# A change to a kernel

A Trainium2 kernel in raw Bass. Each change is traced through the code before it is run; then its result is given, and at the end why.

## The inputs

From the reference program:

~~~python
D_MODEL = 1024
BATCH = 1
SEQ = 512
DEPTH = 1
CHUNK = 64
D_MIX = D_MODEL
LRU_WIDTH = D_MIX // 4
LRU_HEADS = 4
LRU_HEAD_DIM = LRU_WIDTH // LRU_HEADS
CONV_WIDTH = 4
LRU_C = 8.0
FOX_WIDTH = D_MIX // 2
FOX_HEAD_DIM = 64
FOX_HEADS = FOX_WIDTH // FOX_HEAD_DIM
Q_BLOCK = 128
RWKV_WIDTH = D_MIX - LRU_WIDTH - FOX_WIDTH
RWKV_HEAD_DIM = 64
RWKV_HEADS = RWKV_WIDTH // RWKV_HEAD_DIM
DECAY_RANK = 32
AAA_RANK = 32
GATE_RANK = 64
N_GROUPS = 4
EXPERTS_PER_GROUP = 4
N_EXPERTS = N_GROUPS * EXPERTS_PER_GROUP
TOP_K = 2
D_EXPERT = 256
NORM_EPS = 1e-6
GN_EPS = 64e-5
LRU_COLS = 2 * LRU_WIDTH
FOX_COLS = 3 * FOX_WIDTH + FOX_HEADS
RWKV_COLS = 3 * RWKV_WIDTH + DECAY_RANK + AAA_RANK + GATE_RANK
D_IN = LRU_COLS + FOX_COLS + RWKV_COLS
DEPTH_2 = 2
CHUNK_2 = 128
RET_HEADS = 4
RET_QK_DIM = 128
RET_V_DIM = 256
RET_QK_WIDTH = RET_HEADS * RET_QK_DIM
RET_V_WIDTH = RET_HEADS * RET_V_DIM
GMLP_GROUPS = 4
GMLP_WIDTH = D_MODEL
GMLP_GROUP_DIM = GMLP_WIDTH // GMLP_GROUPS
def setup_inputs(seed=0):
    out = dict(first_inputs(seed))
    for name, value in second_inputs(seed + 1).items():
        if name != "x":
            out[name + "_2"] = value
    return out
def setup_inputs(seed=0):
    import zlib
    import numpy as np
    out = dict(_drawn_inputs(seed))
    spreads = {}
    factors = {'lru_ba': 8.0,
     'lru_bx': 8.0,
     'lru_norm_g': 3.165,
     'fox_qnorm_g': 3.039,
     'fox_knorm_g': 4.147,
     'fox_norm_g': 3.015,
     'rwkv_w2': 8.0,
     'rwkv_a0': 3.407,
     'rwkv_kk': 4.609,
     'rwkv_ka': 3.477,
     'rwkv_ln_g': 5.893,
     'rwkv_ln_b': 8.0,
     'norm2_g': 3.059,
     'router_gb': 3.899,
     'router_eb': 5.293,
     'b_ada_2': 3.19,
     'norm1_2': 8.0,
     'norm2_2': 6.185,
     'bs_gmlp_2': 4.513,
     'vnorm_gmlp_2': 28.388,
     'b_pool_2': 51.645,
     'pool_scale_2': 3.768,
     'final_norm_2': 7.975}
    for name, (base, spread) in spreads.items():
        noise = np.random.default_rng([zlib.crc32(name.encode()), seed]).standard_normal(out[name].shape)
        drawn = base * np.exp(spread * noise) if base else spread * noise
        out[name] = __import__('jax').numpy.asarray(drawn.astype(out[name].dtype))
    for name, factor in factors.items():
        out[name] = (out[name] * factor).astype(out[name].dtype)
    return out
~~~

## The kernel

This version passes the check below. Parts that the changes do not touch are left out, as marked.

~~~python
from contextlib import ExitStack, contextmanager
import concourse.bass as bass
import numpy as np
from concourse import mybir
F32 = mybir.dt.float32
F32R = mybir.dt.float32r
I32 = mybir.dt.int32
ALU = mybir.AluOpType
ACT = mybir.ActivationFunctionType
AX = mybir.AxisListType
P = 128
TOK = 512
TB = TOK // P
D = 1024
KT = D // P
SLAB_COLS = 256
SLAB = KT * SLAB_COLS
EPS = 1e-6
GN_EPS = 64e-5
TINY = 1e-36
IN1_PAIRS, OUT1_PAIRS = 6, 2
GROUPS, PER_GROUP = 4, 4
# ... lines 23 to 26 left out
W_COLS = GROUPS * PER_GROUP + 1
# ... lines 28 to 41 left out
CH = 64
NCH = TOK // CH
HEADS = 4
# ... lines 45 to 54 left out
V1, V1_COLS = _places([
# ... lines 56 to 83 left out
    def __call__(self, ins, sem=None, value=None):
# ... lines 85 to 99 left out
def build(nc, t):
    with ExitStack() as whole:
        def sb(name, shape, dt=F32, ctx=whole):
            return ctx.enter_context(nc.sbuf_tensor("sb_" + name, shape, dt))
        def over(name, base, skip, shape, dt=F32):
            return nc.alloc_sbuf_tensor_at("sb_" + name, shape, dt, offset=nc.lookup_mloc(base).addr + 4 * skip)
        def sem(name):
            return whole.enter_context(nc.semaphore(name))
# ... lines 108 to 112 left out
        w_hi = [sb(f"w_hi{j}", [P, SLAB], F32R) for j in range(2)]
        w_lo = [sb(f"w_lo{j}", [P, SLAB], F32R) for j in range(2)]
        T = sb("T", [P, 4, TOK])
        ident = sb("ident", [P, P])
        ones = sb("ones", [P, P])
        vec = sb("vec", [P, 512])
        mod = vec[:, V1_COLS:V1_COLS + ADA_COLS]
        pd = [whole.enter_context(nc.psum_tensor(f"pd{i}", [P, TOK], F32)) for i in range(4)]
        px = [whole.enter_context(nc.psum_tensor(f"px{i}", [P, TOK], F32)) for i in range(4)]
# ... lines 122 to 124 left out
        slab_done = [sem(f"slab_done{j}") for j in range(2)]
# ... lines 126 to 143 left out
        y_val, y_hi_ready, y_ready = sem("y_val"), sem("y_hi_ready"), sem("y_ready")
# ... lines 145 to 147 left out
        def inner(eng, count, first=0):
# ... lines 149 to 155 left out
        def split_next(act, m, j):
            split(act, m + j, 1 - j)
# ... lines 158 to 180 left out
        def slab_starts(pe, m, j):
            pe.wait_ge(w_lo_ready[j], m + 1)
            if not isinstance(m, int) or m > 0:
                pe.wait_ge(slab_out[j], m)
        def slab_rows(pe, m, j, hi, lo, ready=None):
            slab_starts(pe, m, j)
            for k in range(KT):
                if ready is not None:
                    pe.wait_ge(ready[0], ready[1] + k + 1)
                slab_piece(pe, j, k, hi, lo)
        def slab_piece(pe, j, k, hi, lo, at=None):
            for f in range(2):
                cols = slice(k * SLAB_COLS + f * P, k * SLAB_COLS + f * P + P)
# ... lines 194 to 197 left out
            if k == KT - 1:
                last.then_inc(slab_done[j], 1)
# ... lines 200 to 210 left out
        def token_piece(pe, j, b, hi, lo):
            toks = slice(b * P, (b + 1) * P)
            for n in range(KT // 2):
                k, cols = KT // 2 * j + n, slice(n * TOK, (n + 1) * TOK)
# ... lines 215 to 217 left out
            if b == TB - 1:
                last.then_inc(slab_done[j], 1)
            elif j == 1 and b == 1:
                last.then_inc(token_half, 1)
        def norm_squares(act, sq, parts):
            for n in parts:
                act.activation(sq[:, 2 * n:2 * n + 2], xT[:, 2 * n:2 * n + 2], ACT.Square).then_inc(norm_sq, 1)
# ... lines 225 to 228 left out
        def norm_roots(act, u):
            act.wait_ge(norm_sum, u + 1)
            act.activation(T[:, 0, 0:TB], px[0][:, 0:TB], ACT.Sqrt, bias=EPS, scale=1.0 / D).then_inc(norm_root, 1)
        def norm_hi_part(act, u, sq, shift, slab_behind=None, slab_out_raised=None):
            for k in range(KT):
                if k == 4 and slab_behind is not None:
                    act.wait_ge(raw_loaded[0], 16 * slab_behind + 16)
                    act.wait_ge(slab_done[0], slab_behind)
# ... lines 237 to 271 left out
        def slabs_to_x(pe, m, hi, lo, ready, u, sq, added, raised=None):
# ... lines 273 to 275 left out
            for f in range(2):
                for k in range(KT):
                    cols = slice(k * SLAB_COLS + f * P, k * SLAB_COLS + f * P + P)
# ... lines 279 to 286 left out
                last.then_inc(slab_done[1] if f else half_done, 1)
# ... lines 288 to 325 left out
        def raise_scalar(act, tiles, into, gain):
            for k in tiles:
                act.activation(into[:, k], xT[:, k], ACT.Identity, scale=gain(k)).then_inc(ahead_hi, 1)
        def raise_vector(dve, e, tiles, hi, lo, gain):
            for k in tiles:
                dve.wait_ge(ahead_hi, 8 * e + k + 1)
                dve.scalar_tensor_tensor(lo[:, k], xT[:, k], gain(k), hi[:, k].bitcast(F32), ALU.mult,
                                         ALU.subtract).then_inc(ahead_lo, 1)
# ... lines 334 to 343 left out
        def shift_vector(dve, v, shift):
            v(dve.tensor_copy(shift_parts[:, :, 0], shift))
            dve.tensor_tensor(shift_parts[:, :, 1], shift, shift_parts[:, :, 0].bitcast(F32),
                              ALU.subtract).then_inc(shift_ready, 1)
        def shift_keep(dve, e):
            dve.wait_ge(shift_done, e + 1)
            dve.tensor_copy(shift_row[0:2, :], px[1][0:2, 0:SLAB_COLS]).then_inc(shift_kept, 1)
        def ahead_product(dve, v, m, e):
# ... lines 352 to 354 left out
            dve.wait_ge(slab_done[0], m + 1)
# ... lines 356 to 372 left out
        def slabs_to_x_scalar(act, m, sq, u, rotated=False):
# ... lines 374 to 383 left out
            act.copy(by_half(w_hi[1], 0), by_half(raw[1], 0)).then_inc(half_split, 1)
            act.wait_ge(half_out, u - 2)
            act.activation(sq[:, 6], xT[:, 6], ACT.Square).then_inc(half_sq, 1)
            act.preload_act_table(ACT.Sqrt)
            act.wait_ge(slab_out[1], m + 2)
            act.activation(sq[:, 7], xT[:, 7], ACT.Square).then_inc(norm_sq, 1)
            norm_roots(act, u)
            act.copy(by_half(w_hi[1], 1), by_half(raw[1], 1)).then_inc(w_hi_ready[1], 1)
        def slabs_raised_scalar(act, m, sq, u, rotated, raised, gain):
# ... lines 393 to 403 left out
            act.activation(sq[:, 6], xT[:, 6], ACT.Square).then_inc(half_sq, 1)
# ... lines 405 to 407 left out
            act.activation(sq[:, 7], xT[:, 7], ACT.Square).then_inc(norm_sq, 1)
# ... lines 409 to 423 left out
        def norm_vector(dve, v, u, sq, gain, shift=None, m=None):
# ... lines 425 to 428 left out
        def norm_scaled(dve, u, sq, gain, shift=None, v=None, m=None):
# ... lines 430 to 452 left out
        Y = sb("Y", [P, KT, TOK])
        stage = ExitStack()
        M = sb("M", [P, 36, TOK], ctx=stage)
# ... lines 456 to 467 left out
        v_tok = M[:, 32:34].rearrange("p a (b c) -> p (a b) c", b=2)
        k_tok = M[:, 34:36].rearrange("p a (b c) -> p (a b) c", b=2)
        b_tok = M[:, 2:4].rearrange("p a (b c) -> p (a b) c", b=2)
        OT = M[:, 28:30]
        X, XT = (Y[:, n:n + 2].rearrange("p a (t n) -> p (a t) n", t=2) for n in (0, 4))
        S_old, W_sb, U_sb = Y[:, 0, 0:256], Y[:, 0, 256:512], Y[:, 1, 0:256]
        S_bd = (Y[:, 1, 256:512], Y[:, 2, 0:256])
        d_end = small[:, 0:16].rearrange("p (a b) -> p a b", a=2)
        lru_x, lru_g, lb_sum = M[:, 0:2], M[:, 14:16], M[:, 30:32]
        gelu = lru_g
        xc, li, la = Y[:, 6:8], M[:, 18:20], M[:, 16:18]
        lr, lb = W[:, 2:4], W[:, 8:10]
        lh = lr
        lru_sqr = W[:, 4:6]
        ln_c, ln_v, ln_p = M[:, 32:34], M[:, 34:36], M[:, 10:12]
        q_raw = T[:, 0:4]
        v_att, k_att = xT[:, 0:4], xT[:, 4:8]
        o_tok, o_sq = [M[:, n] for n in (0, 1, 8, 9)], T[:, 2]
        qk_square, qk_rstd = Y[:, 2:4], Y[:, 6:8]
        fl_a, fl_b = M[0:8, 0], M[0:8, 1]
        probs, probsT = H[:, 12:16], M[:, 4:8]
        ada_first = [M[:, 12 + 2 * n:14 + 2 * n].rearrange("p a n -> p (a n)") for n in range(ADA_SLOTS)]
        c_row_first = M[:, 18:20].rearrange("p a n -> p (a n)")
        def qz(h):
            return H[:, h]
        def kz(h):
            return xT[:, 4 + h // 2] if h % 2 == 0 else W[:, 12 + h // 2]
        def spare_row(h):
            return slice(64, 65) if h % 2 == 0 else slice(0, 1)
# ... lines 497 to 526 left out
        ln_mean, ln_cen, ln_sq, ln_var, ln_root, y_rwkv = (stage_sem(n) for n in (
# ... lines 528 to 537 left out
        fox_sq, fox_root, fox_scaled, fox_turned, y_fox, fl_in = (stage_sem(n) for n in (
            "fox_sq", "fox_root", "fox_scaled", "fox_turned", "y_fox", "fl_in"))
        qk_norm, sc_inv, o_out, o_late = (stage_sem(n) for n in ("qk_norm", "sc_inv", "o_out", "o_late"))
        def out_there(eng, n):
            if n < LATE:
                eng.wait_ge(o_out, n + 1)
            else:
                eng.wait_ge(o_late, n - LATE + 1)
# ... lines 546 to 551 left out
        qz_ones = stage_sem("qz_ones")
        LAST_LEVEL = TB * (INVERSE_LEVELS - 1)
        UNITS = [(h, qb) for qb in (3, 2, 1, 0) for h in range(8)]
        BESIDE = 4
        LATE = 16
        QK_AT = (4, 8, 12, 16)
# ... lines 558 to 563 stand in the diff
        def _(sp):
            for n in range(4):
                sp.dma_start(xT[:, 2 * n:2 * n + 2], t["x"][:, 2 * n:2 * n + 2]).then_inc(x_loaded[n], 16)
            sp.dma_start(ones[:], t["ones"]).then_inc(vec_loaded, 16)
            sp.dma_start(ident[:], t["ident"]).then_inc(vec_loaded, 16)
            sp.dma_start(vec[:, 0:V1_COLS], t["vec1"]).then_inc(vec_loaded, 16)
# ... lines 570 to 603 left out
        def _(pool):
# ... lines 605 to 609 left out
            pool.wait_ge(slab_done[1], IN1_PAIRS)
# ... lines 611 to 619 left out
        def _(pe):
            pe.wait_ge(vec_loaded, 48)
            pe.wait_ge(squares_added, 4)
            token_sums(pe, M[:, 0], True, True).then_inc(norm_sum, 1)
# ... lines 624 to 844 left out
            pe.wait_ge(slab_out[0], IN1_PAIRS)
# ... lines 846 to 854 left out
            def seq_means():
                pe.wait_ge(seq_s_out, NCH + 1)
                pe.wait_ge(seq_o_out, NCH)
                for j in range(2):
                    pe.matmul((seq_wu, seq_so)[j][:], blk[:], OT[:, j], start=True, stop=True).then_inc(ln_mean, 1)
# ... lines 860 to 890 left out
            def scores(n):
# ... lines 892 to 896 left out
                if n == 0:
                    pe.wait_ge(slab_out[1], IN1_PAIRS)
# ... lines 899 to 905 left out
                pe.matmul(out[:, keys - P:keys], ident[:], maskneg, start=False, stop=True).then_inc(sc_done, 1)
# ... lines 907 to 926 left out
            def turn_block(i, bank):
                pe.wait_ge(fox_scaled, i + 1)
                for k in range(4):
                    last = pe.transpose(bank[:, k * P:(k + 1) * P], o_tok[i][:, k * P:(k + 1) * P], ident[:])
                last.then_inc(fox_turned, 1)
            for n in range(len(UNITS) + 3):
# ... lines 933 to 956 left out
                if n in (21, 24):
                    spread_ln((21, 24).index(n))
                if n in (26, 28):
                    i = (n - 26) // 2
                    pe.wait_ge(y_rwkv, i + 1)
                    turn_block(i, (seq_wu, seq_so)[i])
# ... lines 963 to 970 stand in the diff
            act.preload_act_table(ACT.Sqrt)
            for n in range(4):
                act.wait_ge(x_loaded[n], 16)
                norm_squares(act, M[:, 0:8], [n])
            split(act, 0, 0)
            norm_scalar(act, 0, M[:, 0:8], first=4)
# ... lines 977 to 979 left out
            def store(m, j, dst):
                act.wait_ge(slab_done[j], m + 1)
                for f in range(2):
                    last = act.copy(dst[:, f], pd[2 * j + f][:])
# ... lines 984 to 986 left out
            act.wait_ge(slab_done[0], 1)
            act.copy(A[:, 6], pd[0][:])
            act.wait_ge(fl_in, 1)
            act.activation(fl[0:8], pd[1][0:8], ACT.Identity,
                           bias=v1("fox_fb", rows=slice(0, 8))).then_inc(slab_out[0], 1)
# ... lines 992 to 994 left out
            act.copy(T[32:64, 3], A[32:64, 6]).then_inc(lora_in, 1)
            act.activation(T[64:128, 3], A[64:128, 6], ACT.Sigmoid).then_inc(lora_gate_in, 1)
            act.wait_ge(lora_w, 1)
            for j in range(2):
                act.activation(B_dec[:, j], px[j][:], ACT.Sigmoid, bias=v1("w0", j)).then_inc(dec_out, 1)
            act.wait_ge(lora_a, 1)
            for j in range(2):
                act.activation(B_a[:, j], px[2 + j][:], ACT.Sigmoid, bias=v1("a0", j)).then_inc(gate_a, 1)
# ... lines 1003 to 1005 left out
            for j in range(2):
                act.copy(g_out[:, j], px[j][:]).then_inc(gate_g, 1)
            for j in range(2):
                act.wait_ge(kk_raw, j + 1)
                act.activation(T[:, j], kk[:, j], ACT.Square).then_inc(kk_sq, 1)
            for j in range(2):
# ... lines 1012 to 1016 left out
                act.activation(QR[:, j, 0], b_s[:, j], ACT.Exp, scale=LOG_DECAY).then_inc(decays, 1)
            store(1, 0, A[:, 0:2])
            split(act, 2, 0)
            for j in range(2):
                act.wait_ge(kk_max, j + 1)
                act.activation(T[:, j], T[:, j], ACT.Ln).then_inc(kk_log, 1)
            for j in range(2):
                act.wait_ge(kk_log, j + 1)
                act.activation(T[:, j], T[:, j], ACT.Exp, scale=-0.5).then_inc(kk_root, 1)
# ... lines 1026 to 1039 left out
            def store_tokens(m, j):
                act.wait_ge(*((slab_done[1], m + 1) if j else (token_half, 1)))
# ... lines 1042 to 1044 left out
            def store_late(m, j, dst):
                act.wait_ge(slab_done[j], m + 1)
# ... lines 1047 to 1049 left out
            def store_gelu(m, j, dst):
                act.wait_ge(slab_done[j], m + 1)
# ... lines 1052 to 1062 left out
            def squares(p):
                if p >= 2:
                    act.wait_ge(qk_sum, p - 1)
                if p >= 4:
                    act.wait_ge(slab_out[p // 2 - 2], IN1_PAIRS - 1)
                act.activation(qk_square[:, p % 2], qk_tile(p), ACT.Square).then_inc(qk_sq, 1)
            def root_log(p):
# ... lines 1070 to 1072 left out
                act.activation(qk_rstd[:, p % 2], sum_bank[p % 2][:], ACT.Ln, bias=EPS,
                               scale=1.0 / 64).then_inc(qk_log, 1)
            def inverse_root(p):
                act.wait_ge(qk_log, p + 1)
                act.activation(qk_rstd[:, p % 2], qk_rstd[:, p % 2], ACT.Exp, scale=-0.5).then_inc(qk_scale, 1)
            for n in range(TB * INVERSE_LEVELS):
# ... lines 1079 to 1081 left out
                act.copy(YS[:, n % 2, 0:HEADS * CH], pd[n % 2][:, 0:HEADS * CH]).then_inc(ct_x_out, 1)
# ... lines 1083 to 1088 left out
                if n == 1:
# ... lines 1090 to 1095 left out
                    for j in range(2):
                        a(act.activation(soft[:, j:j + 1], small[:, 20 + j:21 + j], ACT.Identity,
                                         bias=small[:, 22 + j:23 + j]))
# ... lines 1099 to 1116 left out
            def gate(n):
                dst, bias = ((lr, "lru_ba"), (li, "lru_bx"))[n // 2]
                act.wait_ge(lru_gates, n + 1)
                act.activation(dst[:, n % 2], gate_bank[n][:], ACT.Sigmoid, bias=v1(bias, n % 2)).then_inc(lru_acts, 1)
            def heads(n):
# ... lines 1122 to 1124 left out
                act.copy(kz(2 * n + 1), k_att[:, n]).then_inc(qk_ready, 1)
            def lb_log(j):
                act.wait_ge(lru_b, j + 1)
                act.activation(lb_sum[:, j], lb[:, j], ACT.Ln, bias=1.0)
                act.activation(lb[:, j], lb[:, j], ACT.Ln, bias=TINY, scale=2.0).then_inc(lru_log, 1)
            def lb_root(j):
                act.wait_ge(lru_sqrt_in, j + 1)
                act.activation(lb[:, j], lb[:, j], ACT.Exp, scale=0.5).then_inc(lru_b, 1)
            def decay(j):
                act.wait_ge(lru_acts, 2)
                act.activation(la[:, j], lr[:, j], ACT.Exp, scale=small[:, 18 + j:19 + j])
                act.activation(lb[:, j], lr[:, j], ACT.Tanh, scale=small[:, 16 + j:17 + j]).then_inc(lru_b, 1)
# ... lines 1137 to 1148 left out
            def copy_turned(n):
                keys = (UNITS[n][1] + 1) * P
                act.wait_ge(sc_tr, n + 1)
                if n >= 4:
                    act.wait_ge(sc_pv, n - 3)
                act.copy(probsT[:, n % 4, 0:keys], turn_bank[n % 2][:, 0:keys]).then_inc(sc_tr_out, 1)
            def weighted_out(n):
                h, i = UNITS[n][0], n // 8
                if n < LATE:
                    act.wait_ge(sc_pv, n + 1)
# ... lines 1159 to 1165 stand in the diff
            def block_logs(i, count):
                act.wait_ge(fox_sq, i + count)
                act.activation(small[:, 48 + i:48 + i + count], small[:, 44 + i:44 + i + count], ACT.Ln, bias=EPS,
                               scale=1.0 / 512).then_inc(fox_log, 1)
            def block_inverses(i, count, logs):
                act.wait_ge(fox_log, logs)
                act.activation(small[:, 52 + i:52 + i + count], small[:, 48 + i:48 + i + count], ACT.Exp,
                               scale=-0.5).then_inc(fox_root, 1)
            for n in range(len(UNITS) + 4):
                if n < len(UNITS):
                    keys = (UNITS[n][1] + 1) * P
# ... lines 1177 to 1180 left out
                    act.activation(probs[:, n % 4, 0:keys], pd[n % 2][:, 0:keys], ACT.Exp,
                                   bias=small[:, 32 + n % 4:33 + n % 4],
                                   accum_out=small[:, 36 + n % 4:37 + n % 4]).then_inc(sc_exp, 1)
# ... lines 1184 to 1189 left out
                if n in (8, 9):
                    act.wait_ge(ln_cen, n - 7)
                    act.activation(ln_v[:, n - 8], ln_c[:, n - 8], ACT.Square).then_inc(ln_sq, 1)
# ... lines 1193 to 1202 left out
                if n in (12, 14):
                    j = (n - 12) // 2
                    act.wait_ge(lru_val, j + 1)
                    act.activation(lru_sqr[:, j], lh[:, j], ACT.Square).then_inc(lru_sq, 1)
                if n == 18:
                    act.wait_ge(sums_out, 1)
                    act.activation(small[:, 64:68], small[:, 64:68], ACT.Ln, bias=EPS, scale=1.0 / 256)
                    act.activation(small[:, 68:84], small[:, 68:84], ACT.Ln, bias=GN_EPS,
                                   scale=1.0 / CH).then_inc(sums_log, 1)
                if n == 19:
                    act.wait_ge(sums_log, 1)
                    act.activation(small[:, 64:84], small[:, 64:84], ACT.Exp, scale=-0.5).then_inc(ln_root, 1)
                if n == 20:
                    block_logs(0, 2)
                if n == 21:
                    block_inverses(0, 2, 1)
                if n == 24:
                    act.wait_ge(y_lru, 2)
                    split_next(act, IN1_PAIRS - 1, 1)
                if n == 28:
# ... lines 1223 to 1230 stand in the diff
            def ada_begin(n):
                    dve.wait_ge(ada_first_loaded[n % ADA_SLOTS], 16 * (n // ADA_SLOTS) + 16)
                    tile = ada_first[n % ADA_SLOTS]
                    dve.tensor_tensor_reduce(tile, tile, c_row_first, 1.0, 0.0, ALU.mult, ALU.add,
                                             mod[:, n:n + 1]).then_inc(ada_used, 1)
            sq = M[:, 0:8]
# ... lines 1237 to 1302 left out
            tiles = lambda ap: ap.rearrange("p (a b) -> p a b", a=HEADS)
# ... lines 1304 to 1332 left out
            def normalise(p):
                dve.wait_ge(qk_scale, p + 1)
                to, gain = (k_att[:, p], v1("fox_kn")) if p < 4 else (q_raw[:, p - 4], small[:, 30:31])
# ... lines 1336 to 1402 left out
            def chunk_s_out(c):
                dve.wait_ge(seq_s, c + 1)
                for j in range(2):
                    for u in range(2):
                        head, cols = slice(64 * u, 64 * u + 64), slice(j * P + 64 * u, j * P + 64 * u + 64)
# ... lines 1408 to 1412 left out
            dve.wait_ge(slab_out[0], IN1_PAIRS)
# ... lines 1414 to 1432 left out
            def ln_centre(j):
                dve.wait_ge(ln_mean, j + 1)
                v(dve.scalar_tensor_tensor(ln_c[:, j], (seq_wu, seq_so)[j][:], -1.0 / CH, OT[:, j], ALU.mult, ALU.add),
                  ln_cen, j + 1)
            def rwkv_out(j):
                dve.wait_ge(ln_spread, j + 1)
                v(dve.tensor_tensor(ln_p[:, j], ln_p[:, j], (seq_wu, seq_so)[j][:], ALU.mult))
                v(dve.tensor_tensor(Y[:, 6 + j], ln_p[:, j], bonus[:, j], ALU.add), y_rwkv, j + 1)
            def ln_scaled(j):
# ... lines 1442 to 1448 stand in the diff
                b = UNITS[8 * i][1]
                gain = vec[:, V1["fox_norm"]].unsqueeze(2).to_broadcast([P, 4, P])
                v(dve.tensor_tensor(Y[:, 2:6, b * P:(b + 1) * P], bank[:].rearrange("p (k n) -> p k n", k=4), gain,
                                    ALU.mult), y_fox, i + 1)
            def weighted_out(n):
                h, i = UNITS[n][0], n // 8
                dve.wait_ge(sc_pv, n + 1)
                dve.tensor_scalar(o_tok[i][:, h * CH:(h + 1) * CH], out_bank[n % 2][:, 0:CH],
                                  small[:, 40 + n % 4:41 + n % 4], None, ALU.mult).then_inc(o_late, 1)
            for n in range(len(UNITS) + 4):
                c = BESIDE + n
                if n < len(UNITS):
                    keys = (UNITS[n][1] + 1) * P
# ... lines 1462 to 1500 left out
                if n == 22:
                    dve.wait_ge(lru_spread, 1)
                    for j in range(2):
                        v(dve.scalar_tensor_tensor(Y[:, j], lh[:, j], v1("lru_norm", j), seq_so[:], ALU.mult,
                                                   ALU.mult), y_lru, j + 1)
                if n in (23, 26):
                    rwkv_out((23, 26).index(n))
                if n in (24, 25):
                    scale_block(n - 24)
                if n in (28, 30):
                    i = (n - 28) // 2
                    block_out(i, (seq_wu, seq_so)[i])
                if n == 31:
# ... lines 1514 to 1528 stand in the diff
        lay = sb("lay", [P, V2_COLS + ADA_COLS + 16])
        small2 = sb("small2", [P, 72])
        next_mod = sb("next_mod", [P, 16])
        shift_parts = sb("shift_parts", [P, KT, 2], F32R)
        shift_out = sb("shift_out", [P, 2])
        shift_row = sb("shift_row", [P, SLAB_COLS])
        V_tok = V[:].rearrange("p (b a) n -> p b (a n)", b=TB)
# ... lines 1536 to 1540 left out
        moe_raw = [raw[0][:], raw[1][:]] + [over(f"moe_raw{2 + n}", (y_hi, y_lo)[n // 2], (n % 2) * SLAB, [P, SLAB])[:]
# ... lines 1542 to 1553 left out
        hidT_hi = [over(f"hidT_hi{n}", T, TOK + 256 * n, [P, 256], F32R)[:] for n in range(2)]
        hidT_lo = [over(f"hidT_lo{n}", T, 2 * TOK + 256 * n, [P, 256], F32R)[:] for n in range(2)]
        x_hi, x_lo = (over(name, base, 0, [P, KT, TOK], F32R) for name, base in (("x_hi", V), ("x_lo", QK)))
# ... lines 1557 to 1561 left out
        ada_mid = [flat(tile) for tile in (QK[:, 0:2], QK[:, 2:4], O[:, 6:8], MG[:, 6:8])]
        c_row_mid = flat(O[:, 4:6])
        ada_late = [flat(V[:, 2 * n:2 * n + 2]) for n in range(ADA_RING)]
        c_row_late = flat(QK[:, 6:8])
        mod_part = small2[:, 8:8 + ADA_RING]
        cos, sin, decT, decq = MG[:, 0], MG[:, 1], MG[:, 2], MG[:, 3]
# ... lines 1568 to 1573 stand in the diff
        group_ready, group_sum, ranked_all, counted, pos_ready, place_ready = (sem(n) for n in (
            "group_ready", "group_sum", "ranked_all", "counted", "pos_ready", "place_ready"))
        table_ready, pos_turned, gathered, gath_out, comb_ready, weight_mm, weight_ready = (sem(n) for n in (
            "table_ready", "pos_turned", "gathered", "gath_out", "comb_ready", "weight_mm", "weight_ready"))
        moe_loaded = [sem(f"moe_loaded{n}") for n in range(MOE_RAW)]
        moe_hi, moe_lo, moe_used, moe_silu, moe_hid, moe_turned, moe_hT_hi, moe_hT_lo = (
# ... lines 1580 to 1604 left out
        def y_scalar(act, m, j, func, n, yb, vb):
            act.wait_ge(slab_done[j], m + 1)
            act.wait_ge(y_ready, yb + 2 * n - 2)
# ... lines 1608 to 1612 left out
            for f in range(2):
                act.wait_ge(y_val, vb + 2 * n + f + 1)
                act.copy(y_hi[:, bass.ds(2 * n + f, 1)], T[:, tj + f:tj + f + 1]).then_inc(y_hi_ready, 1)
# ... lines 1616 to 1620 left out
        def y_raised(act, vb):
            for f in range(2):
                act.wait_ge(y_val, vb + f + 1)
                act.copy(y_hi[:, f], T[:, f]).then_inc(y_hi_ready, 1)
        def y_vector(dve, v, m, j, value, n, yb, vb, tj=None, wait=None):
# ... lines 1626 to 1628 left out
                dve.wait_ge(*wait)
            tj = 2 * j if tj is None else tj
            for f in range(2):
                value(T[:, tj + f:tj + f + 1], f).then_inc(y_val, 1)
            for f in range(2):
                dve.wait_ge(y_hi_ready, yb + 2 * n + f + 1)
# ... lines 1635 to 1640 stand in the diff
        def round_vector(dve, src, yb):
            for k in range(KT):
                dve.wait_ge(y_hi_ready, yb + k + 1)
                dve.tensor_tensor(y_lo[:, k], src[:, k], y_hi[:, k].bitcast(F32), ALU.subtract).then_inc(y_ready, 1)
            dve.wait_ge(y_ready, yb + KT)
        def add_to_x(dve, v, m, j, tile, gate=None, half=None, between=None):
            if half is None:
                dve.wait_ge(slab_done[j], m + 1)
            for f in range(2):
                if half is not None:
                    dve.wait_ge(*((slab_done[j], m + 1) if f else (half_done, half)))
                to = xT[:, bass.ds(tile + 2 * j + f, 1)]
                bank = pd[2 * j + f][:].unsqueeze(1)
# ... lines 1654 to 1667 left out
        def _(sp):
# ... lines 1669 to 1678 left out
            sp.wait_ge(y_ready, KT)
# ... lines 1680 to 1682 left out
            for q in range(MOE_SLABS):
# ... lines 1684 to 1693 left out
                else:
                    for j in range(2):
                        sp.wait_ge(slab_done[j], LAYERS_AT)
# ... lines 1697 to 1702 left out
            def layer_loads(l, first):
# ... lines 1704 to 1714 left out
                sp.wait_ge(y_ready, Y_LAYERS + Y_PER_LAYER * l + Y_G + KT)
# ... lines 1716 to 1776 left out
        def _(pe):
            router_w = vec[:, V1["router_w"]].rearrange("p (k n) -> p k n", k=KT)
            blocks = [slice(b * P, (b + 1) * P) for b in range(TB)]
# ... lines 1780 to 1786 left out
            def turn_g(k):
                if k >= 2:
                    pe.wait_ge(h_ready, KT + k - 1)
                for b in range(TB):
                    last = pe.transpose(px[2 + k % 2][:, blocks[b]], MG[:, k, blocks[b]], ident[:])
                last.then_inc(ht_done, 1)
            def token_squares(pair, first):
                for f in range(2):
                    for b in range(TB):
                        last = pe.matmul(px[0][:, b:b + 1], pair[:, f, blocks[b]], ones[:, 0:1],
                                         start=(first and f + b == 0), stop=(not first and f == 1),
                                         skip_group_check=True)
                return last
# ... lines 1800 to 1806 stand in the diff
                    slab_piece(pe, j, k, y_hi, y_lo)
                for k in (2 * n - 2, 2 * n - 1):
                    logit_piece(k)
                for k in (2 * n - 2, 2 * n - 1):
                    turn_g(k)
                for k in range(5, KT):
                    slab_piece(pe, j, k, y_hi, y_lo)
# ... lines 1814 to 1870 left out
            def gate_up(x, part):
# ... lines 1872 to 1882 left out
                for n in range(4):
                    k = 4 * part + n
                    cols = slice(n * TOK, (n + 1) * TOK)
# ... lines 1886 to 1900 left out
            def down(x):
# ... lines 1902 to 1908 left out
                for kt in range(2):
                    hi, lo = hidT_hi[x % 2][:, kt * P:(kt + 1) * P], hidT_lo[x % 2][:, kt * P:(kt + 1) * P]
                    for n in range(2):
                        cols = slice(kt * D + n * TOK, kt * D + (n + 1) * TOK)
# ... lines 1913 to 1959 left out
            for l in range(LAYERS):
# ... lines 1961 to 1965 left out
                def branch(at, y_at):
                    with inner(pe, 4) as i:
                        slab_rows(pe, L + at + i, 0, h_hi, h_lo)
                        pe.wait_ge(y_ready, yb + y_at + KT)
# ... lines 1970 to 2041 left out
                def pool_slab(n):
# ... lines 2043 to 2046 left out
                    for gi in range(2):
                        for et in range(2):
                            out = (pd if gi == 0 else px)[2 * j + et][:]
                            for kt in range(2):
                                cols = slice((2 * gi + kt) * SLAB_COLS + et * P,
                                             (2 * gi + kt) * SLAB_COLS + et * P + P)
                                k = 2 * (2 * n + gi) + kt
                                pe.wait_ge(y_ready, yb + Y_PIN + k + 1)
# ... lines 2055 to 2057 left out
                    last.then_inc(slab_done[j], 1)
# ... lines 2059 to 2066 left out
                pe.wait_ge(y_ready, yb + Y_POUT + KT)
# ... lines 2068 to 2070 left out
                def up_down(q, last_group=False):
# ... lines 2072 to 2076 left out
                    else:
                        for n in range(4):
                            slab_rows(pe, at + n // 2, n % 2, h_hi, h_lo)
                    down_ready = (y_ready, yb + Y_FF + 8 * q)
                    if last_group:
                        slabs_to_x(pe, at + 2, y_hi, y_lo, down_ready, 4 + 2 * l, O, 4 * l + 6,
# ... lines 2083 to 2085 left out
                    else:
                        for n in range(4):
                            slab_rows(pe, at + 2 + n // 2, n % 2, y_hi, y_lo, down_ready if n == 0 else None)
                up_down(0)
                with inner(pe, FF_GROUPS - 1, 1) as q:
                    up_down(q)
                up_down(FF_GROUPS - 1, True)
# ... lines 2093 to 2099 stand in the diff
                    act.wait_ge(norm_added, 1)
                act.activation(sq_pairs[n], xT[:, 2 * n:2 * n + 2], ACT.Square).then_inc(norm_sq, 1)
            def keep_turned(k):
# ... lines 2103 to 2109 stand in the diff
                    square_pair(n - 1)
                    keep_turned(2 * n - 2)
                    keep_turned(2 * n - 1)
            square_pair(3)
            act.preload_act_table(ACT.Sqrt)
            keep_turned(6)
            keep_turned(7)
            act.wait_ge(norm_sum, 2)
            act.activation(token_rstd, px[0][:, 0:TB], ACT.Sqrt, bias=EPS, scale=1.0 / D).then_inc(norm_root, 1)
            def moe_split(q):
# ... lines 2120 to 2122 left out
                elif q < 2:
                    act.wait_ge(slab_done[q], LAYERS_AT)
                act.copy(moe_w_hi[q % MOE_W], moe_raw[q % MOE_RAW]).then_inc(moe_hi, 1)
# ... lines 2126 to 2128 left out
            for n in range(2 * KT):
                act.wait_ge(gathered, n + 1)
                act.copy((h_hi, h_lo)[n % 2][:, n // 2], pd[n % 4][:]).then_inc(gath_out, 1)
                if n == 3:
                    act.wait_ge(r_exp_in, 1)
                    act.activation(rt[:, 0:80], rt[:, 0:80], ACT.Exp).then_inc(r_exp, 1)
# ... lines 2135 to 2138 left out
            for x in range(EXPERT_STEPS + 1):
                if x:
# ... lines 2141 to 2143 left out
                    act.copy(hidT_hi[(x - 1) % 2], px[(x - 1) % 2][:, 0:256]).then_inc(moe_hT_hi, 1)
# ... lines 2145 to 2150 left out
                if x == EXPERT_STEPS - 1:
                    act.wait_ge(moe_acc, STAIRS - 1)
                    act.wait_ge(blk_lo, STAIRS - 1)
                    for b in range(TB - 1):
                        act.copy(acc_hi[:, b * D:(b + 1) * D], acc[:, b * D:(b + 1) * D]).then_inc(y_blk_hi, 1)
# ... lines 2156 to 2163 left out
                scale = weight[:, W_COLS - 1:W_COLS] if x < PER_GROUP else weight[:, bass.ds(s_at, 1)]
                act.activation(gated[x % 2], pd[x % 2][:, 0:256], ACT.Silu, scale=scale).then_inc(moe_silu, 1)
# ... lines 2166 to 2170 left out
                if x % PER_GROUP in (1, 2) and i < STAIRS:
# ... lines 2172 to 2177 left out
                    act.copy(sorted_blk[i % 2][:, half], src).then_inc((blk_hi, blk_lo)[half], 1)
            act.wait_ge(moe_acc, STAIRS)
            act.copy(acc_hi[:, 3 * D:4 * D], acc[:, 3 * D:4 * D]).then_inc(y_blk_hi, 1)
# ... lines 2181 to 2189 left out
            for l in range(LAYERS):
# ... lines 2191 to 2195 left out
                act.dma_start(MG[:, 2:4], t["decays"]).then_inc(tables_loaded, 16)
# ... lines 2197 to 2202 left out
                def angle_tables():
# ... lines 2204 to 2207 left out
                    act.activation(cos, turns, ACT.Sin, bias=0.5 * float(np.pi), scale=-1.0).then_inc(tables_ready, 1)
                def plain(m, j, k, func=ACT.Copy, scale=1.0, split_yet=True):
                    if split_yet:
                        split_next(act, m, j)
                    act.wait_ge(slab_done[j], m + 1)
# ... lines 2213 to 2215 left out
                def by_tokens(at, func, pairs_before, behind_first=None, behind_copies=None):
                    for n in range(2):
# ... lines 2218 to 2222 left out
                        for j in range(2):
                            act.wait_ge(*((slab_done[1], m + 1) if j else (token_half, pairs_before + n + 1)))
# ... lines 2225 to 2229 left out
                def round_value(k, yo, vo):
                    act.wait_ge(y_val, vb + vo + k + 1)
                    act.copy(y_hi[:, k], O[:, k]).then_inc(y_hi_ready, 1)
                def branch_gate(m):
                    split_next(act, m, 0)
                    act.wait_ge(slab_done[0], m + 1)
# ... lines 2236 to 2249 left out
                def head_norm(h):
                    act.wait_ge(ret_sum, 4 * l + h + 1)
                    act.activation(T[:, 2], px[2][:], ACT.Sqrt, bias=EPS, scale=1.0 / 256).then_inc(ret_root, 1)
# ... lines 2253 to 2255 left out
                for h in range(HEADS):
# ... lines 2257 to 2262 left out
                    for et in range(2):
                        act.copy(O[:, 2 * h + et], px[et][:]).then_inc(ret_stored, 1)
                    for et in range(2):
                        act.wait_ge(ret_stored, 8 * l + 2 * h + et + 1)
                        act.activation(T[:, et], O[:, 2 * h + et], ACT.Square).then_inc(ret_sq, 1)
                    act.wait_ge(slab_done[j], m + 1)
# ... lines 2269 to 2273 left out
                    act.copy(sum_hi[:], T[:, 0]).then_inc(ret_sum_hi, 1)
# ... lines 2275 to 2285 left out
                act.wait_ge(y_ready, yb + Y_G + KT)
# ... lines 2287 to 2290 left out
                act.activation(small2[:, 16:20], small2[:, 12:16], ACT.Sqrt, bias=EPS,
                               scale=1.0 / D).then_inc(vs_root, 1)
                with inner(act, 3) as i:
                    branch_gate(L + L_BR0 + 1 + i)
                for n in range(4):
# ... lines 2296 to 2299 left out
                    act.wait_ge(slab_done[j], m + 1)
# ... lines 2301 to 2316 left out
                def late_gate(i):
                    j, at = (0, m + i) if i < 3 else (1, m + 2)
                    act.wait_ge(slab_done[j], at + 1)
                    if i < 2:
                        split_front(act, m + i + 1, 4 * l + i + 2)
                        act.wait_ge(y_ready, yb + Y_PIN + 2 * i + 2)
# ... lines 2323 to 2327 left out
                def pool_out(n):
                    act.wait_ge(slab_done[1], m + n + 1)
                    if n:
                        act.wait_ge(y_ready, yb + Y_POUT + 4)
# ... lines 2332 to 2336 left out
                    for k in range(4):
                        act.wait_ge(y_val, vb + VAL_POUT + 4 * n + k + 1)
                        act.copy(y_hi[:, 4 * n + k], T[:, k]).then_inc(y_hi_ready, 1)
                def round_merged(i):
                    act.wait_ge(branch_part, 8 * l + 4 + i + 1)
                    for k in (2 * i, 2 * i + 1):
                        act.copy(h_hi[:, k], MG[:, k]).then_inc(y_hi_ready, 1)
# ... lines 2344 to 2380 left out
                up_down(FF_GROUPS - 1, True)
            u = 2 + 2 * LAYERS
            for a0, a1 in ((0, 2), (2, 4), (4, 6), (6, 7), (7, 8)):
                act.wait_ge(norm_val, 8 * u + a1)
                act.dma_start(t["out"][:, a0:a1], O[:, a0:a1]).then_inc(out_stored, 16)
            act.wait_ge(out_stored, 80)
# ... lines 2387 to 2393 stand in the diff
                                  ht_hi[:, :, k * P:(k + 1) * P].bitcast(F32), ALU.subtract).then_inc(h_ready, 1)
            for n in range(4):
                dve.wait_ge(x_loaded[n], 32)
                add_to_x(dve, v, IN1_PAIRS + n // 2, n % 2, 4 * (n // 2))
                for k in (2 * n, 2 * n + 1):
                    dve.tensor_scalar(MG[:, k], xT[:, k], v1("norm2", k), None, ALU.mult).then_inc(norm_val, 1)
# ... lines 2400 to 2459 left out
            def moe_rest(q):
                dve.wait_ge(moe_hi, q + 1)
                dve.tensor_tensor(moe_w_lo[q % MOE_W], moe_raw[q % MOE_RAW], moe_w_hi[q % MOE_W].bitcast(F32),
                                  ALU.subtract).then_inc(moe_lo, 1)
# ... lines 2464 to 2505 left out
            for x in range(EXPERT_STEPS + 1):
                if x:
                    dve.wait_ge(moe_hT_hi, x)
                    dve.tensor_tensor(hidT_lo[(x - 1) % 2], px[(x - 1) % 2][:, 0:256],
                                      hidT_hi[(x - 1) % 2].bitcast(F32), ALU.subtract).then_inc(moe_hT_lo, 1)
# ... lines 2511 to 2519 left out
                if x == EXPERT_STEPS - 1:
                    for b in range(TB - 1):
                        dve.wait_ge(y_blk_hi, b + 1)
                        dve.tensor_tensor(acc_lo[:, b * D:(b + 1) * D], acc[:, b * D:(b + 1) * D],
                                          acc_hi[:, b * D:(b + 1) * D].bitcast(F32), ALU.subtract).then_inc(y_blk_lo, 1)
# ... lines 2525 to 2541 left out
            dve.tensor_tensor(acc_lo[:, 3 * D:4 * D], acc[:, 3 * D:4 * D], acc_hi[:, 3 * D:4 * D].bitcast(F32),
                              ALU.subtract).then_inc(y_blk_lo, 1)
# ... lines 2544 to 2567 left out
            for l in range(LAYERS):
# ... lines 2569 to 2602 left out
                def remainders(tiles, y_at, lo=y_lo, hi=y_hi, src=O):
                    for k in tiles:
                        dve.wait_ge(y_hi_ready, y_at + k + 1)
                        dve.tensor_tensor(lo[:, k], src[:, k], hi[:, k].bitcast(F32),
                                          ALU.subtract).then_inc(y_ready, 1)
                    dve.wait_ge(y_ready, y_at + k + 1)
# ... lines 2609 to 2611 left out
                def squares_rest(h):
                    dve.wait_ge(ret_sum_hi, 4 * l + h + 1)
                    dve.tensor_tensor(sum_lo[:], T[:, 0], sum_hi[:].bitcast(F32), ALU.subtract).then_inc(ret_sum_lo, 1)
# ... lines 2615 to 2642 left out
                def branch_product(at, i, part=None):
                    m = L + at + i
                    dve.wait_ge(slab_out[0], m + 1)
                    dve.wait_ge(slab_done[1], m + 1)
# ... lines 2647 to 2685 left out
                for k in range(KT):
# ... lines 2687 to 2689 left out
                    bias = b_sgu[:, (k // 2) * P:(k // 2 + 1) * P].unsqueeze(1).to_broadcast([P, TB, P])
# ... lines 2691 to 2697 left out
                for g, w in enumerate(WIN):
# ... lines 2699 to 2705 left out
                    count = vec[:, V1["inv_count"]][:, 16 * g:16 * g + 16].unsqueeze(1).to_broadcast([P, 2, 16])
# ... lines 2707 to 2782 left out
    before, upto, eye = (a.astype(np.float32) for a in (cs < cq, cs <= cq, cs == cq))
# ... lines 2784 to 2813 left out
def lay_out(inputs):
# ... lines 2815 to 2831 left out
    for l in range(LAYERS):
        w = a["w_in_2"][l]
        cols = {n: (token_slabs if n in ("v", "vs") else slabs_of)(w[:, s:e]) for n, s, e in (
# ... lines 2835 to 2912 left out
~~~

## The check

Each version is built for the chip and then run in the instruction-level simulator with its race detector on. The run must end, and the outputs must be finite and agree with the reference within bounds. A version can fail by a data race, a semaphore race, a deadlock, NaN or inf, wrong values, a read of memory that it has not written, or a refusal by the build. The simulator fills memory that was never written with NaN and refuses most reads of bytes that still belong to an earlier tile.

## Change 1, to the kernel above

~~~diff
--- before.py
+++ after.py
@@ -558,6 +558,10 @@
         turn_bank, sum_bank, out_bank = (px[1], pd[3]), (px[2], px[3]), (px[3], pd[2])
         gate_bank = (px[1], px[3], pd[2], pd[3])
         seq_wu, seq_so = px[0], px[2]
+        y_hi_early, y_lo_early, o_last = (over(name, M, n * TOK, [P, count, TOK], dt) for name, n, count, dt in (
+            ("y_hi_early", 16, KT, F32R), ("y_lo_early", 24, KT, F32R), ("o_last", 9, 1, F32)))
+        o_last = o_last[:, 0]
+        LAST_TOKENS = UNITS[-1][1]
         mixers = ExitStack()
         block = mixers.enter_context(nc.Block())
         @block.sync
@@ -963,8 +967,6 @@
                 if n == 32:
                     pe.wait_ge(y_fox, 1)
                     turn_block(2, seq_wu)
-            pe.wait_ge(y_fox, 2)
-            turn_block(3, seq_so)
         @block.scalar
         def _(act):
             a = steps["scalar"] = Steps(act, scalar_steps)
@@ -1159,7 +1161,7 @@
                     act.wait_ge(sc_inv, n + 1)
                     act.activation(o_tok[i][:, h * CH:(h + 1) * CH], out_bank[n % 2][:, 0:CH], ACT.Copy,
                                    scale=small[:, 40 + n % 4:41 + n % 4]).then_inc(o_out, 1)
-                if h == 7:
+                if h == 7 and i < TB - 1:
                     out_there(act, n)
                     act.activation(o_sq, o_tok[i], ACT.Square,
                                    accum_out=small[:, 44 + i:45 + i]).then_inc(fox_sq, 1)
@@ -1223,8 +1225,11 @@
                     block_logs(2, 1)
                 if n == 29:
                     block_inverses(2, 1, 2)
-            block_logs(3, 1)
-            block_inverses(3, 1, 3)
+                if n in (26, 27, 30, 31):
+                    k = {26: 0, 27: 1, 30: 6, 31: 7}[n]
+                    if k >= 6:
+                        act.wait_ge(y_rwkv, k - 5)
+                    act.copy(y_hi_early[:, k], Y[:, k]).then_inc(y_hi_ready, 1)
         @block.vector
         def _(dve):
             v = steps["vector"] = Steps(dve, vector_steps)
@@ -1442,7 +1447,7 @@
                 dve.scalar_tensor_tensor(ln_p[:, j], ln_c[:, j], v1("ln_g", j), g_out[:, j], ALU.mult, ALU.mult)
                 v(dve.scalar_tensor_tensor(bonus[:, j], bonus[:, j], v1("ln_b", j), g_out[:, j], ALU.add, ALU.mult))
             def scale_block(i):
-                dve.wait_ge(fox_root, (1, 1, 2, 3)[i])
+                dve.wait_ge(fox_root, (1, 1, 2)[i])
                 v(dve.tensor_scalar(o_tok[i], o_tok[i], small[:, 52 + i:53 + i], None, ALU.mult), fox_scaled, i + 1)
             def block_out(i, bank):
                 dve.wait_ge(fox_turned, i + 1)
@@ -1514,15 +1519,22 @@
                     scale_block(2)
                 if n == 34:
                     block_out(2, seq_wu)
-            scale_block(3)
-            block_out(3, seq_so)
+                if n in (29, 32):
+                    k = (29, 32).index(n)
+                    dve.wait_ge(y_hi_ready, k + 1)
+                    dve.tensor_tensor(y_lo_early[:, k], Y[:, k], y_hi_early[:, k].bitcast(F32),
+                                      ALU.subtract).then_inc(y_ready, 1)
+            dve.wait_ge(o_late, len(UNITS) - LATE)
         mixers.close()
         stage.close()
         nc.clear_and_free_semaphores(stage_sems)
         nc.all_engine_barrier()
+        V, QK = (sb(n, [P, KT, TOK]) for n in ("V", "QK"))
         y_hi = sb("y_hi", [P, KT, TOK], F32R)
         y_lo = sb("y_lo", [P, KT, TOK], F32R)
-        V, QK, MG = (sb(n, [P, KT, TOK]) for n in ("V", "QK", "MG"))
+        MG = sb("MG", [P, KT, TOK])
+        for now, early in ((y_hi, y_hi_early), (y_lo, y_lo_early)):
+            assert nc.lookup_mloc(now).addr == nc.lookup_mloc(early).addr
         O = Y
         v2 = sb("v2", [P, LAYERS, V2_COLS])
         b_ada = sb("b_ada", [P, LAYERS * ADA_COLS])
@@ -1568,6 +1580,9 @@
         pos, ang, turns = MG[:, 4], MG[:, 5], MG[:, 6]
         SCT, KD, QD, ST, ST3 = MG[:, 4], MG[:, 5], MG[:, 6], MG[:, 7], T[:, 3]
         w_sgu, tri, b_sgu = QK[:, 5], QK[:, 6, 0:P], QK[:, 7]
+        last_sq, last_root, last_scaled, last_turned, last_out = (sem(n) for n in (
+            "last_sq", "last_root", "last_scaled", "last_turned", "last_out"))
+        last_logged = sem("last_logged")
         stage2_loaded = sem("stage2_loaded")
         route_loaded = sem("route_loaded")
         ht_done, logits, r_exp_in, r_exp = (sem(n) for n in ("ht_done", "logits", "r_exp_in", "r_exp"))
@@ -1635,6 +1650,12 @@
                 dve.tensor_tensor(y_lo[:, bass.ds(2 * n + f, 1)], T[:, tj + f:tj + f + 1],
                                   y_hi[:, bass.ds(2 * n + f, 1)].bitcast(F32), ALU.subtract).then_inc(y_ready, 1)
             dve.wait_ge(y_ready, yb + 2 * n + 2)
+        Y_ORDER = (0, 1, 6, 7, 2, 3, 4, 5)
+        last_sum, last_log, last_inv = (T[:, 0, n:n + 1] for n in range(3))
+        def round_rest(dve, n):
+            dve.wait_ge(y_hi_ready, n + 1)
+            dve.tensor_tensor(y_lo[:, Y_ORDER[n]], Y[:, Y_ORDER[n]], y_hi[:, Y_ORDER[n]].bitcast(F32),
+                              ALU.subtract).then_inc(y_ready, 1)
         def round_scalar(act, src, yb):
             for k in range(KT):
                 act.copy(y_hi[:, k], src[:, k]).then_inc(y_hi_ready, 1)
@@ -1800,7 +1821,20 @@
             for n in range(4):
                 m, j = IN1_PAIRS + n // 2, n % 2
                 if n == 0:
-                    slab_rows(pe, m, j, y_hi, y_lo, (y_ready, 0))
+                    slab_starts(pe, m, 0)
+                    for i, k in enumerate(Y_ORDER):
+                        if i == 2:
+                            pe.wait_ge(last_scaled, 1)
+                            for f in range(4):
+                                last = pe.transpose(px[0][:, blocks[f]], o_last[:, blocks[f]], ident[:])
+                            last.then_inc(last_turned, 1)
+                        pe.wait_ge(y_ready, i + 1)
+                        for f in range(2):
+                            cols = slice(k * SLAB_COLS + f * P, k * SLAB_COLS + f * P + P)
+                            pe.matmul(pd[f][:], w_hi[0][:, cols], y_hi[:, k], start=(i == 0), stop=False)
+                            pe.matmul(pd[f][:], w_hi[0][:, cols], y_lo[:, k], start=False, stop=False)
+                            last = pe.matmul(pd[f][:], w_lo[0][:, cols], y_hi[:, k], start=False, stop=(i == KT - 1))
+                    last.then_inc(slab_done[0], 1)
                     continue
                 slab_starts(pe, m, j)
                 for k in range(5):
@@ -2093,7 +2127,15 @@
         @block.scalar
         def _(act):
             a = steps["scalar"].again(act)
-            round_scalar(act, Y, 0)
+            act.activation(T[:, 2], o_last, ACT.Square, accum_out=last_sum).then_inc(last_sq, 1)
+            act.wait_ge(last_sq, 1)
+            act.activation(last_log, last_sum, ACT.Ln, bias=EPS, scale=1.0 / 512).then_inc(last_logged, 1)
+            act.wait_ge(last_logged, 1)
+            act.activation(last_inv, last_log, ACT.Exp, scale=-0.5).then_inc(last_root, 1)
+            split_next(act, IN1_PAIRS, 0)
+            act.wait_ge(last_out, 1)
+            for n in range(4, KT):
+                act.copy(y_hi[:, Y_ORDER[n]], Y[:, Y_ORDER[n]]).then_inc(y_hi_ready, 1)
             def square_pair(n):
                 act.wait_ge(slab_out[n % 2], IN1_PAIRS + n // 2 + 1)
                 if n == 3:
@@ -2103,7 +2145,7 @@
                 act.wait_ge(ht_done, k + 1)
                 act.copy(ht_hi[:, :, k * P:(k + 1) * P], px[2 + k % 2][:].rearrange(
                     "p (b n) -> p b n", b=TB)).then_inc(norm_hi, 1)
-            for n in range(4):
+            for n in range(1, 4):
                 if n < 3:
                     split_next(act, IN1_PAIRS + n // 2, n % 2)
                 if n:
@@ -2387,7 +2429,17 @@
         @block.vector
         def _(dve):
             v = steps["vector"].again(dve)
-            round_vector(dve, Y, 0)
+            round_rest(dve, 2)
+            round_rest(dve, 3)
+            dve.wait_ge(last_root, 1)
+            dve.tensor_scalar(o_last, o_last, last_inv, None, ALU.mult).then_inc(last_scaled, 1)
+            dve.wait_ge(last_turned, 1)
+            gain = vec[:, V1["fox_norm"]].unsqueeze(2).to_broadcast([P, 4, P])
+            dve.tensor_tensor(Y[:, 2:6, LAST_TOKENS * P:(LAST_TOKENS + 1) * P],
+                              px[0][:].rearrange("p (k n) -> p k n", k=4), gain, ALU.mult).then_inc(last_out, 1)
+            for n in range(4, KT):
+                round_rest(dve, n)
+            dve.wait_ge(y_ready, KT)
             def turned_rest(k):
                 dve.wait_ge(norm_hi, KT + k + 1)
                 dve.tensor_tensor(ht_lo[:, :, k * P:(k + 1) * P], px[2 + k % 2][:].rearrange("p (b n) -> p b n", b=TB),
~~~

### Trace

1. Hunks in order.
 - Setup: `over` views on `M`: `y_hi_early` (slots 16–23), `y_lo_early` (24–31), `o_last` (slot 9). `LAST_TOKENS = UNITS[-1][1]` = 0.
 - PE, first block: `turn_block(3, seq_so)` and its wait `y_fox, 2` go.
 - Scalar, first block: the square of block i=3, `block_logs(3, 1)` and `block_inverses(3, 1, 3)` go. Copies into `y_hi_early` tiles 0, 1, 6, 7 are added at n = 26, 27, 30, 31.
 - Vector, first block: `scale_block(3)` and `block_out(3, ...)` go. `y_lo_early` tiles 0 and 1 are added at n = 29, 32, and a closing wait on `o_late`.
 - Allocation order becomes V, QK, y_hi, y_lo, MG, with asserts. There are six new semaphores.
 - `Y_ORDER`, `last_sum/log/inv` in `T[:, 0, 0:3]`, and `round_rest`.
 - Second block: PE slab (6, 0) is written out, with a transpose into `px[0]`. Scalar and vector get the norm of the last block and the remaining roundings.

2. Addresses. `M` has 36 slots of 512 fp32. V takes 0–7, QK 8–15, y_hi 16–23, y_lo 24–31, MG 32–39. Before, the order was y_hi, y_lo, V, QK, MG, so MG stays in place and the total is unchanged. The two asserts compare y_hi and y_lo with the early views. They hold when V takes M's base after `stage.close()`. The `over` helper is used elsewhere on live bases such as `T`, so the views follow an existing form.

3. Is `o_last` the right tile? `o_tok` is `[M[:, n] for n in (0, 1, 8, 9)]`, so index 3 is slot 9. UNITS runs qb 3, 2, 1, 0, so i=3 is qb 0, which matches `LAST_TOKENS`. Its eight heads are n = 24..31, all at or above LATE=16, written by the vector engine's `weighted_out` with `o_late`. Increments total 16, and the new `dve.wait_ge(o_late, len(UNITS) - LATE)` waits for 16 before the block closes. That wait also replaces the scalar's removed `out_there` for n=31, so the stage semaphore is quiet before it is cleared.

4. Other removed waits. `fox_sq` now reaches 3, and the remaining `block_logs(2, 1)` asks 3. `fox_root` and `fox_log` serve scale_block 0..2 through `(1, 1, 2)[i]`. `y_fox` reaches 3, and the largest printed PE wait is 1. No printed wait asks for a fourth count.

5. Early writes to M16 and M17 (scalar, n=26, 27). `la` is M16:18. At n=24 the scalar executes `act.wait_ge(y_lru, 2)`, and `y_lru` is raised after `lh` has been used, so the scan that consumed `la` has finished. The same wait orders the reads of `Y[:, 0]` and `Y[:, 1]`.

6. Early writes to M22 and M23 (n=30, 31). `act.wait_ge(y_rwkv, k - 5)` gives 1 and 2. The vector raises them at n=23 and n=26, after reading `ln_p`, `bonus` and the bank. Whatever `bonus` and `g_out` occupy, their reads for tile j precede y_rwkv j+1. Their exact slots are left out.

7. Early writes to M24 and M25 (vector, n=29, 32). They wait `y_hi_ready` 1 and 2, which come from scalar trips 26 and 27. The named neighbours OT (28:30) and lb_sum (30:32) are not in these slots. Other users of slots 20–27 may stand in the left-out lines. The vector is past both `rwkv_out` calls by then, so tensors it read itself are finished with.

8. Could these waits form a cycle? Vector trip 29 needs scalar trip 26, and scalar trips 30 and 31 need vector trips 23 and 26. Each points to an earlier trip. No printed line makes scalar trip 26 need a vector trip as late as 29.

9. Counts across the barrier. y_hi_ready is 4 in order 0, 1, 6, 7; y_ready is 2. Both are `sem` on `whole`, so the stage clear does not touch them. In the second block `round_rest(2)` and `(3)` wait 3 and 4 and do tiles 6 and 7, making y_ready 4. The scalar adds n=4..7 (tiles 2, 3, 4, 5) to reach 8. `round_rest(4..7)` waits 5..8, ending with y_ready 8 = KT. PE uses the same `Y_ORDER` and waits i+1, so at i=4 it waits 5 for tile 2. Each y_ready follows the vector's wait on the matching y_hi_ready, which covers y_hi for PE as well. Later bases start at KT, unchanged.

10. Second-block dependencies. Scalar: Square with `accum_out`, wait last_sq 1, Ln, wait last_logged 1, Exp, last_root. The Trainium skill's page VectorE: DVE Perf Modes warns that even same-engine results need a semaphore; here every small-column hand-over has one. Vector: waits last_root, scales `o_last` in place (the scalar's read is finished), raises last_scaled. PE at i=2 waits for it, transposes four blocks into `px[0]`, raises last_turned. Vector reads `px[0]`, writes `Y[:, 2:6, 0:128]`, raises last_out. The scalar waits for it before copying tiles 2–5. PE reaches i=2 because y_ready is already 2. No cycle.

11. Does moving `split_next(act, IN1_PAIRS, 0)` ahead of the last roundings hang? It splits slab (6, 1). If its raw load were queued behind `sp.wait_ge(y_ready, KT)`, scalar, SP and vector would lock. The loads are left out. Slab (6, 0) is split in the first block at n=24, so loads for this pair begin there, and raw[1] is released once slab (5, 1) has been split and its remainder taken. Nothing printed places the load behind that wait. The loop now starts at n=1, so slab (6, 1) is split once, not twice.

12. PSUM. pd[0] and pd[1] carry one group each, start at i=0, stop at i=7. The transposes go to px[0], another bank, so the Trainium skill's PSUM rule that a first matmul clears the written-bits of its whole bank does not reach the sums. px[0] is next used by `token_squares`, after this slab; PE has by then waited y_ready 5, which follows last_out, hence the vector's read.

13. Operands. y_hi, y_lo and the early views are F32R; o_last and ident are fp32 into an fp32 bank. The vector product has one PSUM input, as the PSUM page of the Trainium skill requires. `fox_norm` is in the first-stage vector, where `norm2` and `router_w` are still read in this block.

14. Does anything overwrite o_last before it is used? Slot 9 is now QK[:, 1], and `ada_mid[0]` is QK[:, 0:2]. A DMA there before the transposes would race. The ring also holds O[:, 6:8], with its row in O[:, 4:6]; O is Y, so those loads must follow the printed `sp.wait_ge(y_ready, KT)`, and y_ready 8 comes after last_turned. Whether the QK member is issued with them is left out. The second-block tiles in T are written by the scalar after the barrier, and no printed line touches T earlier there.

15. Weighing. Counts, orders and banks all close on printed lines. The riskiest new access is o_last living in QK[:, 1] past the barrier; the line that closes it, as far as the print shows, is `sp.wait_ge(y_ready, KT)`. What remains is a possible data race with left-out users of slots 9 and 20–25, or a left-out load order. The forecast is that this version passes.

Verdict before the run: it passes the check (chance of passing: 75 in 100).

### Result

The version read memory that it had not written, or went out of bounds.

~~~text
RuntimeError: Attempt to read data for sbuf tensor sb_o_last_53 (id: 30) accessed memory that's potentially conflicting with
  - sb_M (line 103, 
~~~

## Trying a fix

The message says that a read through `sb_o_last` met bytes still belonging to `sb_M`; it is cut after `line 103,`. The vector's `weighted_out` writes the last block through `o_tok[3]`, which is `M[:, 9]`. The only printed reads of these bytes as `o_last` come after the barrier, first the scalar's `Square`. The setup hunk made the second name without moving its producer to it. Equal addresses do not transfer ownership, so step 2's reliance on existing `over` views is insufficient. The same slip awaits `y_hi` and `y_lo`: early tiles are written through `y_hi_early` and `y_lo_early`, then read under the new names. A repair must give producer and consumer one handle. Rebinding `o_tok[3]` and both `y` names covers every printed access and keeps the reserved allocations.

~~~diff
--- before.py
+++ after.py
@@ -562,4 +562,5 @@
             ("y_hi_early", 16, KT, F32R), ("y_lo_early", 24, KT, F32R), ("o_last", 9, 1, F32)))
         o_last = o_last[:, 0]
+        o_tok[3] = o_last
         LAST_TOKENS = UNITS[-1][1]
         mixers = ExitStack()
@@ -1536,4 +1537,5 @@
         for now, early in ((y_hi, y_hi_early), (y_lo, y_lo_early)):
             assert nc.lookup_mloc(now).addr == nc.lookup_mloc(early).addr
+        y_hi, y_lo = y_hi_early, y_lo_early
         O = Y
         v2 = sb("v2", [P, LAYERS, V2_COLS])
~~~

All eight heads will write `o_last` under the name that later reads it, and the first-block roundings will keep their handles in the second block. Shapes, addresses, waits and space totals stay unchanged. The main risk is a fault hidden by this early stop: a left-out load into `ada_mid[0]`, which shares `QK[:, 1]` with `o_last`, or a left-out user of the early rounding slots. Passing is more likely than not. Chance of passing: 69 in 100.

The patched version passed the check.

The run confirms that the two rebindings pass the check (not run on a chip). The refused read was of `sb_o_last`, and only the line for `o_tok[3]` changes who writes that tensor. The two lines were tested together, so the line for `y_hi` and `y_lo` is not proven needed. The patch gives up no overlap and no part of the change. It only quiets the check: addresses, values, order and waits stay the same, and only the tensor names differ.

## Why change 1 failed

The rule comes from the check: bytes belong to the tensor that last wrote them, and most reads under another name are refused even at the same address. Before the change, slot 9 was written, squared, scaled and transposed through `o_tok[3]` alone, and `y_hi` and `y_lo` were first written after the barrier under the names that read them.

On the printed code a chip would read the right bytes: `dve.wait_ge(o_late, len(UNITS) - LATE)` and the barrier precede the read. Only the checker objects (chip not run).

The trace in hindsight. Step 3 stopped short. It asked "Is `o_last` the right tile?", found index 3 at slot 9, matched its block to `LAST_TOKENS`, and went on to the count of `o_late`. It even named the writer, `weighted_out`, but did not ask under which tensor the bytes were written. Step 2 accepted the views because they "follow an existing form", which says nothing of who writes them.

The stated check "refuses most reads of bytes that still belong to an earlier tile"; with `over` creating a new tensor and no printed write to `o_last` before the Square, the refusal could be foreseen.

Step 9's counts hold, but it has the same gap: it let PE and `round_rest` read `y_hi` tiles that had been written as `y_hi_early`. Step 14 searched for a later overwrite of slot 9, and step 15 took that as the riskiest point; the patched version still has QK over those bytes and passes, so it was not the fault. Step 15's forecast of a pass is false: its list of what remains, a data race or a load order, leaves out which tensor owns the bytes.

To carry over. When a change reads old bytes through a new overlapping tensor, check that the last write before each read used that same tensor name, since this simulator tracks ownership by tensor and equal addresses are not enough.
